# A change to a kernel

A Trainium2 kernel in raw Bass. Each change is traced through the code before it is run; then its result is given, and at the end why.

## The inputs

From the reference program:

~~~python
D_MODEL = 1024
BATCH = 1
SEQ = 256
DEPTH = 1
N_HEADS = 8
QK_NOPE_DIM = 64
QK_ROPE_DIM = 32
V_HEAD_DIM = 64
Q_LORA_RANK = 256
KV_LORA_RANK = 256
ROPE_THETA = 10000.0
ATTN_WIDTH = N_HEADS * V_HEAD_DIM
Q_BLOCK = 128
FOURIER_GROUPS = 8
FOURIER_GROUP_DIM = 64
FOURIER_WIDTH = FOURIER_GROUPS * FOURIER_GROUP_DIM
N_BRANCHES = 2
N_EXPERT_GROUPS = 4
EXPERTS_PER_GROUP = 8
N_EXPERTS = N_EXPERT_GROUPS * EXPERTS_PER_GROUP
TOP_K_INNER = 2
D_EXPERT = 256
N_ADA = 6
EPS = 1e-6
IN_SIZES = (Q_LORA_RANK, KV_LORA_RANK, QK_ROPE_DIM, FOURIER_WIDTH, N_BRANCHES * D_MODEL)
IN_SPLITS = tuple(int(v) for v in np.cumsum(IN_SIZES)[:-1])
IN_COLS = int(sum(IN_SIZES))
DEPTH_2 = 2
GRID_W = 64
CTX_LEN = 256
HEAD_DIM = 64
NA_HEADS = D_MODEL // 2 // HEAD_DIM
NA_WIN_ROWS = 8
NA_WIN_COLS = 16
DIFF_HEAD_DIM = 64
DIFF_V_DIM = 2 * DIFF_HEAD_DIM
DIFF_HEADS = D_MODEL // 2 // DIFF_V_DIM
NA_WIDTH = NA_HEADS * HEAD_DIM
DIFF_QK_WIDTH = DIFF_HEADS * 2 * DIFF_HEAD_DIM
N_MOD = 9
def setup_inputs(seed=0):
    out = dict(first_inputs(seed))
    for name, value in second_inputs(seed + 1).items():
        if name != "x":
            out[name + "_2"] = value
    return out
def setup_inputs(seed=0):
    import zlib
    import numpy as np
    out = dict(_drawn_inputs(seed))
    spreads = {}
    factors = {'g_norm_mix': 8.0,
     'g_q_lat': 8.0,
     'g_kv_lat': 8.0,
     'b_gates': 8.0,
     'g_norm_ffn': 2.821,
     'b_router_group': 6.133,
     'b_router_expert': 8.0,
     'na_rpb_2': 6.134}
    for name, (base, spread) in spreads.items():
        noise = np.random.default_rng([zlib.crc32(name.encode()), seed]).standard_normal(out[name].shape)
        drawn = base * np.exp(spread * noise) if base else spread * noise
        out[name] = __import__('jax').numpy.asarray(drawn.astype(out[name].dtype))
    for name, factor in factors.items():
        out[name] = (out[name] * factor).astype(out[name].dtype)
    return out
~~~

## The kernel

This version passes the check below. Parts that the changes do not touch are left out, as marked.

~~~python
import concourse.bass as bass
from concourse import mybir
from contextlib import ExitStack
import numpy as np
P = 128
D = 1024
KD = D // P
S = 256
TB = S // P
EPS = 1e-6
H1, NOPE, ROPE, VD = 8, 64, 32, 64
QKD = NOPE + ROPE
LORA = 256
KL = LORA // P
NG, NE8 = 4, 8
NEXP = NG * NE8
# ... lines 17 to 19 left out
NA_H, DF_H, HD = 8, 4, 64
# ... lines 21 to 24 left out
PAGE = 2048
SLOTS = 3
UNIT_PAGES = 3
# ... lines 28 to 45 left out
NPAGES = _n
G_AT = (7, 8, 9, 10, 11, 12, 13, 14)
UP_AT = {"uq": 4, "uk": 5, "uv": 6}
BR_AT = 15
MIX_ORDER = {**{at: PAGE_AT["win_g"] + q for q, at in enumerate(G_AT)}, **{UP_AT[_k]: PAGE_AT[_k] for _k in UP_AT},
             **{BR_AT + 2 * (_q % 2) + _q // 2: PAGE_AT["br"] + _q for _q in range(4)}}
assert sorted(MIX_ORDER) == sorted(MIX_ORDER.values()) == list(range(PAGE_AT["win_g"], PAGE_AT["wout"]))
MOD_AT, _n = {}, 0
for _name, _c in (("first", 8), ("gates", 13), ("moe", 25), ("ctx_ff", FF_UNITS), ("ff00", FF_UNITS),
                  ("mixer", 5), ("ff01", FF_UNITS), ("ff10", FF_UNITS), ("cin", 6), ("ff11", 3)):
    MOD_AT[_name] = _n
# ... lines 57 to 65 left out
MOE_PAGES = NEXP * UNIT_PAGES
GSLOTS = S // P + NG - 1
NUNIT = NEXP
# ... lines 69 to 75 stand in the diff
    f32, f32r, bf16, i32 = mybir.dt.float32, mybir.dt.float32r, mybir.dt.bfloat16, mybir.dt.int32
    ALU, ACT, AX = mybir.AluOpType, mybir.ActivationFunctionType, mybir.AxisListType
    ctx = ExitStack()
    with ctx:
        def sb(name, shape, dt=f32):
            return ctx.enter_context(nc.sbuf_tensor(name, shape, dt))
        sems = {}
        def sem(name):
            if name not in sems:
                sems[name] = ctx.enter_context(nc.semaphore(name))
            return sems[name]
        raw = sb("raw", [P, SLOTS, PAGE])
        with nc.sbuf_tensor("W6F", [P, 2 * SLOTS, PAGE], f32) as W6F:
            pass
        W6 = sb("W6", [P, 2 * SLOTS, PAGE], f32r)
        WH, WL = W6[:, 0:SLOTS, :], W6[:, SLOTS:2 * SLOTS, :]
        mraw = sb("mraw", [P, MSLOTS, PAGE])
        MACC = sb("MACC", [P, 2, 2, FU])
        HT = sb("HT", [P, KD, S])
# ... lines 95 to 101 stand in the diff
        YC2 = sb("YC2", [P, 2, KD, S], f32r)
        YCH, YCL = YC2[:, 0], YC2[:, 1]
        with nc.sbuf_tensor("XRR", [P, KD * S], f32r) as XRR:
            pass
        XR = sb("XR", [P, KD, S])
# ... lines 107 to 111 left out
        V = sb("V", [P, NVEC])
        CA = sb("CA", [P, KD, 3])
        EPSC = sb("EPSC", [P, 1])
# ... lines 115 to 120 stand in the diff
        ROTB = sb("ROTB", [P, P])
        WRT = sb("WRT", [P, KD, NG + NEXP])
        BRT = sb("BRT", [P, NG + NEXP])
# ... lines 124 to 126 left out
        DFTS = CTf[:, 0:1024].rearrange("p (t c n) -> p t c n", t=TB, c=2)
        DFTD = CTf[:, 1024:1280].rearrange("p (c n) -> p c n", c=2)
        WKR = CTf[:, 1280:1536].rearrange("p (k n) -> p k n", k=KD)
# ... lines 130 to 132 left out
        MASK = sb("MASK", [P, GRID])
        LAMT = sb("LAMT", [P, 8])
# ... lines 135 to 140 stand in the diff
        def reg(off, *dims, parts=P):
            n = int(np.prod(dims))
            v = R[0:parts, off:off + n]
            names = "abcd"[:len(dims)]
            if len(dims) == 1:
                return v
            return v.rearrange(f"p ({' '.join(names)}) -> p {' '.join(names)}",
                               **{names[i]: dims[i] for i in range(1, len(dims))})
        G = reg(0, 16, S)
        XS = reg(0, KD, S)
# ... lines 151 to 166 left out
        RW = reg(8192, 8, 80)
# ... lines 168 to 178 left out
        XRf = XR[:].rearrange("p k t -> p (k t)")
# ... lines 180 to 182 left out
        XG.append(tuple(RR[:, a * D:(a + 1) * D].rearrange("p (k n) -> p k n", k=KD) for a in range(2)))
        XG_OF = (0, 1, 2, 1, 0)
# ... lines 185 to 203 stand in the diff
        BY_POOL = [(u, part) for u in range(1, WHOLE) for part in range(2) if (u, part) not in BY_VECTOR]
        def low_done(u, part):
            if (u, part) in EARLY:
                return sem("expert_early_low"), EARLY.index((u, part)) + 1
            if (u, part) in BY_VECTOR:
# ... lines 209 to 215 stand in the diff
        P2 = reg(5120, 2, 2, 512)
        PROBA = reg(5120, 4, 512)
# ... lines 218 to 236 left out
        ACC, GU, MODB, MISC = (0, 1, 2, 3), (4, 5), 6, 7
# ... lines 238 to 245 left out
        def down_low(u):
            low = XRR if u % 2 else RR[:, 6144:6144 + PAGE]
            return [low[:, j * D:(j + 1) * D] for j in range(2)]
# ... lines 249 to 255 stand in the diff
            return PS[TURN if isinstance(i, int) and 0 <= m + 1 - MOD_AT["moe"] < 15 else MODB]
        slot = [sem(f"page_in_{i}") for i in range(SLOTS)]
        mslot = [sem(f"mod_page_in_{i}") for i in range(MSLOTS)]
        s_hi = sem("page_hi")
# ... lines 260 to 263 left out
        s_tile = sem("tile_done")
        s_fa = sem("act_read_tile")
        s_fd = sem("dve_read_tile")
        s_modev = sem("mod_taken")
# ... lines 268 to 271 left out
        s_gu, s_gsil, s_ghid, s_gturn, s_ght, s_gdown = (sem("expert_gate_up"), sem("expert_silu"), sem("expert_hid"),
                                                         sem("expert_turned"), sem("expert_hid_copied"), sem("expert_down"))
        s_os, s_osl, s_sct, s_scd = (sem("group_out_high"), sem("group_out_low"), sem("group_scattered"),
                                     sem("group_added"))
        s_em, s_gat, s_xh, s_xl, s_aux, s_auxd = (sem("group_onehot"), sem("group_gathered"), sem("group_hi"), sem("group_lo"),
# ... lines 277 to 287 left out
        def tile(name, n, banks, reader, page=None, own=None, free=None):
            for i in range(n):
                ends = page(i) if callable(page) else None if page is None else page + i
                if own is not None:
                    ready = own
                elif ends is None:
                    done[0] += 1
                    ready = (s_tile, done[0])
                else:
                    ready = (s_page, ends + 1)
                if free is not None:
                    rel = free(i)
                else:
                    freed[reader] += 1
                    rel = ({"act": s_fa, "dve": s_fd}[reader], freed[reader])
                b = banks[i % len(banks)]
                tiles[name, i] = (b, ready, rel)
                order.append((name, i))
        PA = {name: at - (MOE_PAGES if at > PAGE_AT["moe"] else 0) for name, at in PAGE_AT.items()}
        RPAGES = NPAGES - MOE_PAGES
        QA_AT, VA_AT = (PA["proj_a"] + 3, PA["proj_a"] + 4), (PA["proj_a"] + 2, PA["proj_a"] + 5)
        MID_ORDER = {**{QA_AT[_q]: PAGE_AT["proj_a"] + 4 + _q for _q in range(2)},
                     **{VA_AT[_q]: PAGE_AT["proj_a"] + 2 + _q for _q in range(2)}}
# ... lines 311 to 318 stand in the diff
        tile("rotk", 1, (2,), "dve")
        def query(h):
            tile(f"qh{h}", 1, ((0, 1)[h % 2],), "dve", page=UP_AT["uq"] if h == 3 else None)
# ... lines 322 to 345 left out
        for half in range(2):
            for kind in range(2):
                for q in (2 * half, 2 * half + 1):
                    tile(f"br{'af'[kind]}{q}", 1, ((2, 3), (4, 5))[kind][q % 2:q % 2 + 1], "dve",
                         page=BR_AT + 2 * half + kind if q % 2 else None)
# ... lines 351 to 420 left out
        prev_free, last = {}, {}
# ... lines 422 to 425 left out
        def bank(name, i=0):
            return PS[tiles[name, i][0]]
# ... lines 428 to 435 left out
        NORMS = [
# ... lines 437 to 451 left out
        def norm_tile(n, k):
            return FIRST_TILES[k] if n == 0 else XR[:, k, :]
        def norm_factor(n):
            return PS[MISC][:, S:2 * S] if n == 0 else RT[:, 0:S]
# ... lines 456 to 462 stand in the diff
        MID_NORM = {"ctx_ff": ((2, "ss3"), (6, "ss4")), "ff00": ((2, "ss5"),), "ff01": (), "ff10": (), "ff11": ()}
        ONE, BOTH = (1,), (1, 2)
        PASSES, _u = {}, 0
        for name, n, src, acc, parts in (
                ("ctx_ff", FF_UNITS, "yc", "acc_ctx", ((1, (ONE, BOTH)), (1, (BOTH, ONE)), (1, (ONE, BOTH)), (1, (BOTH, ONE)),
                                                            (2, (BOTH, BOTH)), (1, (ONE, BOTH)), (1, (ONE, ONE)),
                                                            (1, (BOTH, ONE)), (1, (BOTH, BOTH)), (1, (ONE, BOTH)))),
                ("ff00", FF_UNITS, "y", "acc_00", ((1, (ONE, ONE)), (1, (ONE, ONE)), (1, (ONE, ONE)), (1, (ONE, ONE)),
                                                          (FF_UNITS - 4, (ONE, ONE)))),
# ... lines 472 to 476 left out
        def units(eng, parts, unit, between=()):
# ... lines 478 to 493 left out
        def _(sp):
            def page(p, i=0):
                if p >= SLOTS:
                    sp.wait_ge(s_lo, i * 2 * UNIT_PAGES + (p + 1 - SLOTS))
                src = MIX_ORDER[p] if p in MIX_ORDER and isinstance(i, int) else \
                    MID_ORDER[p] if p in MID_ORDER and isinstance(i, int) else \
                    i * 2 * UNIT_PAGES + p + (MOE_PAGES if p >= PA["ctx_ff"] else 0)
                sp.dma_start(raw[:, p % SLOTS, :], pages[src]).then_inc(slot[p % SLOTS], 16)
            def mod_page(m, i=0):
                if m >= MSLOTS:
                    sp.wait_ge(s_macc, i * 2 + (m + 1 - MSLOTS))
                sp.dma_start(mraw[:, m % MSLOTS, :], mpages[mod_at(m) if isinstance(i, int) else i * 2 + m]).then_inc(mslot[m % MSLOTS], 16)
            for m in range(MOD_AT["gates"]):
                sp.dma_start(FIRST[m], mpages[m].rearrange("p (k n) -> p k n", k=KD)).then_inc(sem(f"first_in_{m}"), 16)
# ... lines 508 to 510 left out
            for p in range(1, PA["moe"]):
                if p == SLOTS - 1:
                    mod_page(8)
                    sp.wait_ge(sem("first_rows"), len(FIRST))
# ... lines 515 to 527 stand in the diff
                    mod_page(m)
            mod_page(MOD_AT["moe"])
            sp.wait_ge(sem("group_known"), 1)
# ... lines 531 to 535 left out
            def expert_page(u, part):
                return pages[first[u // NE8] + (UNIT_PAGES * (u % NE8) + part)]
            sp.wait_ge(s_lo, PA["ctx_ff"])
# ... lines 539 to 574 stand in the diff
                    for p in range(PA["proj_a"], PA["ff01"]):
                        page(p)
# ... lines 577 to 579 left out
                elif name == "cin":
                    for p in range(PA["cin"], PA["ff11"]):
                        page(p)
                        for m in {0: (0,), 4: (1,), 6: (2,), 8: (3,), 10: (4,), 12: (5,)}.get(p - PA["cin"], ()):
# ... lines 584 to 590 stand in the diff
                    units(sp, PASSES[name][5], unit)
        @block.gpsimd
        def _(pool):
            def rest(p, i=0):
                pool.wait_ge(s_hi, i * SLOTS + (p + 1))
                nc.gpsimd.tensor_tensor(WL[:, p % SLOTS, :], raw[:, p % SLOTS, :], WH[:, p % SLOTS, :].bitcast(f32),
                                        ALU.subtract).then_inc(s_lo, 1)
# ... lines 598 to 613 left out
            parts = []
# ... lines 615 to 642 left out
            for u in range(1, WHOLE):
# ... lines 644 to 649 left out
                if u - 1 in SPLIT_DOWN:
                    pool.wait_ge(sem("expert_down_high"), u - 1)
                    for j in range(2):
# ... lines 653 to 667 stand in the diff
                norm_low_page(n)
                at = behind
            ring(at, RPAGES - at)
        @block.tensor
        def _(pe):
# ... lines 673 to 681 left out
            def arrived(p, i=0):
                pe.wait_ge(s_lo, i * 2 * UNIT_PAGES + (p + 1))
# ... lines 684 to 686 left out
            def mod_product(m, i=0, nv=1):
                pe.wait_ge(s_macc, i * 2 + (m + 1))
                if m:
                    pe.wait_ge(s_modev, i * 2 + m)
# ... lines 691 to 706 left out
            def norm_groups(n):
                ps = opened(pe, f"ss{n}")
                pe.wait_ge(s_sq, NCH * (n + 1))
                for k in range(KD):
                    rows = slice(GW * (k % NG4), GW * (k % NG4 + 1))
                    last = mm(ps[rows, 0:S], ONES[:, 0:GW], XR[:, k, :], start=(k < NG4), stop=(k >= KD - NG4),
                              skip_group_check=True)
# ... lines 714 to 880 left out
            pe.wait_ge(sem("in_small"), 16 * N_SMALL)
# ... lines 882 to 895 stand in the diff
            ps = opened(pe, "rotk")
            pe.wait_ge(sem("kr_sin"), 1)
            mm(ps[NOPE:QKD, 0:S], ROTA[NOPE:QKD, NOPE:QKD], KS[NOPE:QKD, :], start=True, stop=True).then_inc(s_tile, 1)
            def gate(q):
                linear(G_AT[q], opened(pe, f"g{q}"), Y)
            def up_query(t):
# ... lines 902 to 907 left out
                last.then_inc(s_tile if t < 3 else s_page, 1)
            def up_key(t):
# ... lines 910 to 915 left out
                last.then_inc(s_tile if t < 1 else s_page, 1)
# ... lines 917 to 944 left out
            def scores1(h):
# ... lines 946 to 951 left out
                last.then_inc(s_tile, 1)
            def turn1(h):
# ... lines 954 to 959 left out
                last.then_inc(s_tile, 1)
            def pv1(pair):
                ps = opened(pe, f"o{pair}")
                pe.wait_ge(sem("pt1"), 2 * pair + 2)
                for kb in range(TB):
                    for side in range(2):
                        h = 2 * pair + side
                        last = mm(ps[VD * side:VD * (side + 1), 0:S], V1[:, kb, h * VD:(h + 1) * VD], PT1[:, side, kb, :],
                                  start=(kb == 0), stop=(kb == TB - 1), skip_group_check=True)
                last.then_inc(sem("o1_done"), 1)
# ... lines 970 to 975 stand in the diff
                        for q in range(2):
                            last = mm(ps[:, q * S:(q + 1) * S], FT[:, 2 * fp + q, tb * P:(tb + 1) * P],
                                      DFTD[:].rearrange("p c n -> p (c n)"), start=True, stop=True)
                        last.then_inc(s_tile, 1)
# ... lines 980 to 988 left out
            for t in range(2):
# ... lines 990 to 995 left out
                last.then_inc(s_tile, 1)
# ... lines 997 to 1024 left out
            def logits():
                ps = opened(pe, "rt")
                for k in range(KD):
                    pe.wait_ge(s_yf, KD + k + 1)
                    last = mm(ps[0:NG + NEXP, 0:S], WRT[:, k, :], XS[:, k, :], start=(k == 0), stop=(k == KD - 1),
                              skip_group_check=True)
                last.then_inc(s_tile, 1)
            def turn_logits():
# ... lines 1033 to 1036 left out
                last.then_inc(s_tile, 1)
# ... lines 1038 to 1051 left out
            def gather(j, r):
                ps = PS[gather_bank(j, r)]
                if r == 0:
# ... lines 1055 to 1064 stand in the diff
                for k in range(4):
                    for t in range(TB):
                        last = mm(ps[:, k * P:k * P + m], YT[:, t, (4 * r + k) * P:(4 * r + k + 1) * P], EM[j % 2][:, t, 0:m],
                                  start=(t == 0), stop=(t == TB - 1), skip_group_check=True)
                last.then_inc(s_gat, 1)
            def aux(j):
                ps = PS[aux_bank(j)]
                if j == LAST:
                    pe.wait_ge(sem("last_tokens"), 2)
                elif j > 2:
                    pe.wait_ge(s_xl, 2 * j + 2)
                elif j == 2:
                    pe.wait_ge(s_auxd, 2)
                elif j == 0:
                    pe.wait_ge(sem("comb"), 1)
                for t in range(TB):
                    nc.tensor.transpose(ps[:, t * P:(t + 1) * P], EM[j % 2][:, t, :], IDENT[:])
                for t in range(TB):
                    last = mm(ps[:, S:S + NE8], EM[j % 2][:, t, :], CW8[:, t, :], start=(t == 0), stop=(t == TB - 1),
                              skip_group_check=True)
                last.then_inc(s_aux, 1)
            def to_tokens(ps, slots, r):
                for b in range(2):
                    k = 2 * r + b
                    for j in slots:
                        for part in OS[j]:
                            last = mm(ps[:, b * S:(b + 1) * S], part[:, k * P:(k + 1) * P], ET[:, j % 3, :],
                                      start=(j == slots[0] and part is OS[j][0]), stop=(j == slots[-1] and part is OS[j][1]),
                                      skip_group_check=True)
                return last
            def scatter(g, r):
                slots = (0, 1) if g == 0 else (g + 1,)
                if r == 0:
                    pe.wait_ge(s_osl, 2 * (slots[-1] + 1))
                    pe.wait_ge(s_auxd, 2 * (g + 3))
                else:
                    pe.wait_ge(s_scd, 4 * g + r)
                to_tokens(PS[SPARE], slots, r).then_inc(s_sct, 1)
            def last_scatter():
                for r in range(4):
                    if r % 2 == 0:
                        pe.wait_ge(s_osl, 2 * (GSLOTS - 1) + r // 2 + 1)
                    to_tokens(opened(pe, "acc_moe", r), (GSLOTS - 1,), r).then_inc(s_tile, 1)
# ... lines 1108 to 1114 stand in the diff
                    pe.wait_ge(s_ghid, t - 1)
                    if u == WHOLE:
# ... lines 1117 to 1123 stand in the diff
            def gate_up(t, half):
                if JOBS[t][1] == LAST:
# ... lines 1126 to 1143 left out
                for part in range(2):
                    pe.wait_ge(*low_done(u, part))
# ... lines 1146 to 1174 left out
            def down(t):
# ... lines 1176 to 1183 left out
                if u in SPLIT_DOWN:
# ... lines 1185 to 1187 left out
                    for j in range(2):
                        for n in range(2):
# ... lines 1190 to 1192 left out
                            last = mm(o, HTH[:, j, :], wl[j][:, cols], start=False, stop=(u % NE8 == NE8 - 1 and j == 1),
                                      skip_group_check=True)
# ... lines 1195 to 1197 left out
                if slot_j == LAST:
                    for n in range(2):
                        for j in range(2):
                            half = slice(HALF * j, HALF * (j + 1))
                            last = mm(PS[out_banks(slot_j)[n]][half, :], HTT[:, 0, half],
                                      w[:, j * D + n * 512:j * D + n * 512 + 512], start=(u == WHOLE), stop=(u == NUNIT - 1),
                                      skip_group_check=True)
# ... lines 1205 to 1224 left out
            for t in range(NJOB):
# ... lines 1226 to 1238 left out
                if j > 1 and 1 <= e <= 4:
                    scatter(j - 2, e - 1)
# ... lines 1241 to 1251 stand in the diff
                if t == NJOB - 3:
                    norm_total(2)
            turn_hid(NJOB - 1)
            down(NJOB - 1)
            def mid_norm(name, u, n):
                pe.wait_ge(s_modev, MOD_AT[name] + u - 1)
# ... lines 1258 to 1263 left out
            linear(PA["proj_a"], opened(pe, "kac0"), YC, inc=False, ready=lambda k: y_ready(5, k),
                   behind=lambda: norm_groups(6)).then_inc(s_tile, 1)
            norm_total(6)
            linear(PA["proj_a"] + 1, opened(pe, "kac1"), YC, inc=False).then_inc(s_tile, 1)
# ... lines 1268 to 1290 left out
            for a in range(NA_N + 3):
                if a < NA_N:
# ... lines 1293 to 1298 left out
                    for side in range(2):
                        rows = slice(HD * side, HD * (side + 1))
# ... lines 1301 to 1439 left out
        def _(act):
# ... lines 1441 to 1498 left out
            def after(p):
                while at[0] <= min(p + SLOTS, cap[0]):
                    split(at[0])
                    at[0] += 1
# ... lines 1503 to 1546 left out
            def start_half(p, half):
                cols = slice(half * PAGE // 2, (half + 1) * PAGE // 2)
                act.wait_ge(slot[p], 16)
                f(WH[:, p, cols], raw[:, p, cols], ACT.Copy).then_inc(s_hi if half else sem("start_half_high"), 1)
# ... lines 1551 to 1565 left out
            for k in range(KD):
                f(XS[:, k, :], FIRST_TILES[k], ACT.Identity, bias=MODT[:, ADA + k, 0:1]).then_inc(s_xs, 1)
# ... lines 1568 to 1570 left out
            f(CSA, ANG, ACT.Sin).then_inc(sem("csa"), 1)
# ... lines 1572 to 1580 stand in the diff
            after(PA["win_f"])
            after(PA["win_f"] + 1)
# ... lines 1583 to 1623 left out
            def gathered_hi(j, r):
                act.wait_ge(s_gat, 2 * j + r + 1)
                ps = PS[gather_bank(j, r)]
                rows = ps[:, :].rearrange("p (k n) -> p k n", k=4)
                if j == LAST:
                    f(XWHOLE[:, 4 * r:4 * r + 4, :], rows[:, :, 0:HALF], ACT.Copy).then_inc(sem("last_tokens"), 1)
                    return
                f(XGH[j][:, 4 * r:4 * r + 4, :], rows, ACT.Copy).then_inc(s_xh, 1)
# ... lines 1632 to 1670 left out
            for t in range(NJOB):
# ... lines 1672 to 1675 left out
                act.wait_ge(s_gu, t + 1)
# ... lines 1677 to 1692 left out
                    expert_split(u + 2, 1)
                if j > 1 and e == 0:
# ... lines 1695 to 1717 stand in the diff
            after(PA["ctx_ff"] - 1)
            out_copy(GSLOTS - 1)
# ... lines 1720 to 1724 left out
            for dst, src in ((BT0, small["bt"][:, 0:BTN]), (BT1, small["bt"][:, BTN:]), (CSB, small["csb"]),
                             (ROTB[:], small["rotb"])):
                act.dma_start(dst, src).then_inc(sem("in_mid"), 16)
# ... lines 1728 to 1817 left out
        def _(dve):
# ... lines 1819 to 1962 left out
            v.tensor_copy(MODT[:, 0:16, 0], first_mods).then_inc(s_modev, len(FIRST))
            v.scalar_tensor_tensor(out=NA_[:], in0=first_mods[:, 8:16], scalar=1.0, in1=vec("g_mix", 0, KD),
                                   op0=ALU.add, op1=ALU.mult).then_inc(sem("norm_gain"), 1)
            dve.wait_ge(s_modev, MOD_AT["gates"])
            dve.wait_ge(sem("norm_gain"), 1)
            norm_tiles(0, range(KD + 2))
# ... lines 1969 to 1974 stand in the diff
            free(v.tensor_tensor(KS[NOPE:QKD, :], ps, CSA[NOPE:QKD, 1, :], ALU.mult), "kr")
            dve.wait_ge(*tiles["kr", 0][2])
            v.memset(ST[:, 28:29], 0.0).then_inc(sem("kr_sin"), 1)
            dve.wait_ge(*tiles["sslat", 0][2])
# ... lines 1979 to 2035 left out
            def max1(h):
                ps = filled(dve, f"s{h}")
                c = 4 * (h % 2)
                v.tensor_reduce(ST[:, c:c + 2], two(ps), AX.X, ALU.max, negate=True).then_inc(sem("mx1"), 1)
# ... lines 2040 to 2046 left out
            for h in range(H1 + 4):
# ... lines 2048 to 2053 left out
                        free(v.tensor_copy(U2[:, tb, :, fp * S:(fp + 1) * S].rearrange("p c (q n) -> p q c n", q=2),
                                           ps[:, :].rearrange("p (q c n) -> p q c n", q=2, c=2)), "fd", t)
# ... lines 2056 to 2062 stand in the diff
                    dve.wait_ge(sem("lam_dot"), 1)
                if h >= 4:
# ... lines 2065 to 2082 left out
            dve.wait_ge(s_modev, 12)
# ... lines 2084 to 2153 left out
            link(v.tensor_scalar(gid, gid, -float(NE8 * UNIT_PAGES), float(PAGE_AT["moe"] + NG * NE8 * UNIT_PAGES), ALU.mult, ALU.add))
# ... lines 2155 to 2162 left out
            def onehot(j):
                at = here if j else dest
                if j > 1:
                    dve.wait_ge(s_aux, j - 1)
                if j:
                    link(v.tensor_scalar(here, dest, -float(P * j), None, ALU.add))
                for t in range(TB):
                    if j == LAST:
                        last = v.tensor_scalar(EM[j % 2][:, t, :].rearrange("p (a n) -> p a n", a=2),
                                               IOTA[:, 0:HALF].unsqueeze(1).broadcast_to([P, 2, HALF]), at[:, t:t + 1], None,
                                               ALU.is_equal)
                        continue
                    last = v.tensor_scalar(EM[j % 2][:, t, :], IOTA, at[:, t:t + 1], None, ALU.is_equal)
                last.then_inc(s_em, 1)
# ... lines 2177 to 2192 left out
            w1, w2, gp = RW[:, 6, 10:12], RW[:, 6, 12:14], RW[:, 6, 14:16]
# ... lines 2194 to 2199 left out
            link(v.tensor_tensor(w2, w2, gp, ALU.mult))
            link(v.tensor_tensor(oh1, oh1, over(w1, NE8), ALU.mult))
# ... lines 2202 to 2209 stand in the diff
                v.tensor_tensor(XGL[j][:, k, :], ps[:, :].rearrange("p (k n) -> p k n", k=4),
                                XGH[j][:, k, :].bitcast(f32), ALU.subtract).then_inc(s_xl, 1)
            def aux_copy(j):
                dve.wait_ge(s_aux, j + 1)
                ps = PS[aux_bank(j)]
                v.tensor_copy(ET[:, j % 3, :], ps[:, 0:S]).then_inc(s_auxd, 1)
                v.tensor_copy(CWS[:, j, :], ps[:, S:S + NE8]).then_inc(s_auxd, 1)
            def add_tokens(g, r):
# ... lines 2218 to 2222 left out
                last.then_inc(s_scd, 1)
# ... lines 2224 to 2258 left out
            for t in range(NJOB):
# ... lines 2260 to 2291 left out
                if j > 1 and 1 <= e <= 4:
# ... lines 2293 to 2305 stand in the diff
                    norm_head(2)
                if t == NJOB - 2:
# ... lines 2308 to 2320 left out
            dve.wait_ge(sem("in_mid"), 16 * N_MID)
# ... lines 2322 to 2494 left out
    def put(name, x, at=0, width=PAGE):
# ... lines 2496 to 2513 left out
    moe = np.concatenate([_ff_pages(a["w_expert_gate"][0, e], a["w_expert_up"][0, e], a["w_expert_down"][0, e])
                          for e in range(NEXP)])
# ... lines 2516 to 2556 left out
    dftd = np.zeros((P, 2, P), f32)
# ... lines 2558 to 2562 left out
    dfts = (np.stack([np.cos(th), -np.sin(th)], axis=1) * norm).astype(f32)
    dfts = dfts.reshape(TB, P, 2, S).transpose(1, 0, 2, 3)
# ... lines 2565 to 2577 left out
    wrt = np.concatenate([a["w_router_group"][0], a["w_router_expert"][0].reshape(D, NEXP)], axis=1)
    wrt = wrt.reshape(KD, P, NG + NEXP).transpose(1, 0, 2)
# ... lines 2580 to 2593 left out
~~~

## The check

Each version is built for the chip and then run in the instruction-level simulator with its race detector on. The run must end, and the outputs must be finite and agree with the reference within bounds. A version can fail by a data race, a semaphore race, a deadlock, NaN or inf, wrong values, a read of memory that it has not written, or a refusal by the build. The simulator fills memory that was never written with NaN and refuses most reads of bytes that still belong to an earlier tile. The race detector takes semaphore waits and drains, with what follows from them, as order. Queue order serves between TensorE's matmuls and transposes, except in the row-tile case below; on another engine it does not order a compute instruction's write after an earlier compute instruction's read, whatever the distance. It also counts as data races, when nothing orders them, two engines on one PSUM bank and 32-partition quadrant, reads included; two matmuls from different row tiles of one tiling mode into one bank and quadrant; and two Pool instructions in which different Q7 cores both read or both write the same 16 partitions, the cores being counted from each operand's start partition. A wait on an engine's compute instruction covers its earlier compute instructions. Most reads of SBUF or PSUM bytes last written under another tensor's name are refused, padding included.

## Change 1, to the kernel above

~~~diff
--- before.py
+++ after.py
@@ -69,7 +69,7 @@
 JOBS = [(_u, _j) for _u in range(NE8) for _j in range(2)] + [(_u, 1 + _u // NE8) for _u in range(NE8, NUNIT)]
 NJOB = len(JOBS)
 DONE_AT = {_u: _t for _t, (_u, _j) in enumerate(JOBS)}
-MOD_JOBS = list(range(1, 16)) + list(range(17, 37, 2))
+MOD_JOBS = list(range(1, 16)) + [17, 18, 19, 21, 22, 23, 25, 26, 27, 29]
 assert len(MOD_JOBS) == MOD_AT["ctx_ff"] - MOD_AT["moe"]
 assert MOD_AT["ctx_ff"] + 6 == (MOD0 + 40) // 2 and 2 * MOD_AT["ff11"] >= MOD1 + 64
 def build(nc, pages, mpages, acts, vecs, mbias, small):
@@ -95,7 +95,8 @@
         with nc.sbuf_tensor("CTR", [P, KD * S], f32r) as CTR:
             pass
         CT = sb("CT", [P, KD, S])
-        with nc.sbuf_tensor("YHF", [P, KD * S], f32) as YHF:
+        with nc.sbuf_tensor("YHF", [P, KD * S], f32) as YHF, nc.sbuf_tensor("YLF", [P, KD * S], f32) as YLF, \
+                nc.sbuf_tensor("YC2F", [P, 2, KD * S], f32) as YC2F:
             pass
         YH = sb("YH", [P, KD, S], f32r)
         YL = sb("YL", [P, KD, S], f32r)
@@ -115,6 +116,8 @@
         ONES = sb("ONES", [P, P])
         SIL = sb("SIL", [P, 2, S])
         MSK = sb("MSK", [P, S])
+        with nc.sbuf_tensor("HHF", [P, 2 * S], f32) as HHF:
+            pass
         HH = sb("HH", [P, 2, S], f32r)
         HL = sb("HL", [P, 2, S], f32r)
         IDENT = sb("IDENT", [P, P])
@@ -135,6 +138,8 @@
         LAMV = MSK[:].rearrange("p (a b) -> p a b", a=4)
         ST = sb("ST", [P, 32])
         S1 = sb("S1", [P, 2, DF_H * TB])
+        STACK = sb("STACK", [P, ROPE])
+        NROPE = P // ROPE
         with nc.sbuf_tensor("RR", [P, 11008], f32r) as RR:
             pass
         R = sb("R", [P, 11008])
@@ -185,19 +190,27 @@
         XGH, XGL = ([XG[a][i] for a in XG_OF] for i in range(2))
         EARLY = [(0, 0), (0, 1)]
         LAST, WHOLE, HALF = GSLOTS - 1, NUNIT - NE8, P // 2
-        XWHOLE = YHF[:, 0:D // 2].rearrange("p (k n) -> p k n", k=KD)
-        RING = [raw[:, i, :] for i in range(SLOTS)] + [W6F[:, i, :] for i in (0, 1, 3, 4, 2, 5)]
-        RING_BEHIND = {3 + i: WHOLE - 2 + (page > 3) for i, page in enumerate((0, 1, 3, 4, 2, 5))}
+        XWHOLE = HHF[:].rearrange("p (k n) -> p k n", k=KD)
+        RING_BUFFER = {"yt": [reg(4096, PAGE)], "xg2": [reg(0, PAGE)], "xg0": [YHF[:, 0:D], YLF[:, 0:D]],
+                       "yc0": [YC2F[:, 0, :]], "yc1": [YC2F[:, 1, :]],
+                       **{f"raw{i}": [raw[:, i, :]] for i in range(SLOTS)}, **{f"w{i}": [W6F[:, i, :]] for i in range(2 * SLOTS)}}
+        RING = ("xg2", "xg0", "yt", "raw0", "raw1", "raw2", "w0", "w3", "yc0", "yc1", "w1", "w4", "w2", "w5", "xg2", "xg0")
+        RING_BEHIND = {0: WHOLE - NE8 - 1, 1: NE8 - 1, 6: WHOLE - 2, 7: WHOLE - 2, 8: WHOLE - 1, 9: WHOLE - 1, 10: WHOLE - 2,
+                       11: WHOLE - 1, 12: WHOLE - 2, 13: WHOLE - 1, 14: WHOLE, 15: WHOLE}
         def ring_page(u, part):
             return 2 * (u - WHOLE) + part
+        def ring_columns(u, part, k):
+            halves = RING_BUFFER[RING[ring_page(u, part)]]
+            if len(halves) == 1:
+                return halves[0][:, k * S:(k + 1) * S]
+            return halves[k // 4][:, (k % 4) * S:(k % 4 + 1) * S]
         def expert_raw(u, part):
-            if u >= WHOLE:
-                return RING[ring_page(u, part) % len(RING)]
             return raw[:, (2 * u + part) % SLOTS, :]
         def expert_in(u, part):
             if u >= WHOLE:
                 n = ring_page(u, part)
-                return sem(f"expert_ring_in_{n % len(RING)}"), 16 * (n // len(RING) + 1)
+                name = RING[n]
+                return sem(f"expert_ring_in_{name}"), 16 * len(RING_BUFFER[name]) * (RING[:n + 1].count(name))
             n = 2 * u + part
             return sem(f"expert_page_in_{n % SLOTS}"), 16 * (n // SLOTS + 1)
         BY_VECTOR = [(u, 1) for u in range(NE8 + 2, WHOLE, 2)]
@@ -209,7 +222,7 @@
                 return sem("expert_vector_low"), BY_VECTOR.index((u, part)) + 1
             return s_mlo, BY_POOL.index((u, part)) + 1
         def down_page(u):
-            return reg(6144, PAGE) if u % 2 == 0 else XRf if u < 3 * NE8 else reg(4096, PAGE)
+            return reg(6144, PAGE) if u % 2 == 0 else XRf if u < WHOLE + 2 else reg(4096, PAGE)
         QA = reg(0, 4, S)
         KA = reg(1024, 4, 2 * S)
         VA = reg(3072, NKT, 512)
@@ -249,7 +262,7 @@
         def out_banks(j):
             return (5, 6) if j == 1 else (0, 1)
         def gather_bank(j, r):
-            return {(0, 1): 3, (1, 0): 1, (1, 1): 0, (2, 1): 6}.get((j, r), 5)
+            return {(0, 1): 3, (1, 0): 1, (1, 1): 0, (2, 1): 6, (4, 0): MODB}.get((j, r), 5)
         def aux_bank(j):
             return (TURN, 6, TURN, 5, 5)[j]
         def mod_bank(m, i=0):
@@ -311,8 +324,8 @@
         def sums(name, page):
             tile(name, 4, ACC, "dve", page=lambda i: page if i == 3 else None)
         tile("ss0", 1, (5,), "act")
+        tile("sslat", 1, (5,), "act")
         tile("kr", 1, (2,), "dve")
-        tile("sslat", 1, (5,), "act")
         tile("q", 1, (0,), "dve", PA["win_q"])
         tile("kv", 1, (1,), "dve", PA["win_kv"])
         tile("f", 2, (3, 4), "dve", PA["win_f"])
@@ -456,7 +469,7 @@
         FIRST_OF = {"moe": 1, "ctx_ff": 2, "ff00": 4, "ff01": 7, "ff10": 8, "ff11": 10}
         TAIL = {"ff01": 8, "ff10": 9, "ff11": 11}
         SPLITS = [sum(1 for x in NORMS[:n] if x[1] in OPERANDS) for n in range(len(NORMS) + 1)]
-        N_SMALL, N_MID = 10, 4
+        N_SMALL, N_TABLES, N_MID = 3, 7, 4
         GROUPED = (0, 2, 3, 4, 5, 6)
         TOTAL_IN = {("ctx_ff", 2): 3, ("ctx_ff", 6): 4, ("ff00", 2): 5}
         CAST_BEHIND = {at: n for at, n in TOTAL_IN.items() if NORMS[n][1] in OPERANDS}
@@ -515,13 +528,14 @@
                     sp.dma_start(WKR, small["wkr"]).then_inc(sem("in_small"), 16)
                     sp.dma_start(ROTA, small["rota"]).then_inc(sem("in_small"), 16)
                 page(p)
-                if p == SLOTS - 1:
-                    for dst, src in ((IDENT[:], small["ident"]),
-                                     (DFTD, small["dftd"]), (DFTS, small["dfts"]), (WRT[:], small["wrt"]),
+                if p == SLOTS + 2:
+                    for dst, src in ((DFTD, small["dftd"]), (DFTS, small["dfts"]), (WRT[:], small["wrt"]),
                                      (BRT[:], small["brt"].partition_broadcast(P)), (MASK[:], small["mask"]),
                                      (REV[:], small["rev"].partition_broadcast(P)),
                                      (LAMV, small["lam"].partition_broadcast(P))):
-                        sp.dma_start(dst, src).then_inc(sem("in_small"), 16)
+                        sp.dma_start(dst, src).then_inc(sem("in_tables"), 16)
+                if p == SLOTS - 1:
+                    sp.dma_start(IDENT[:], small["ident"]).then_inc(sem("in_small"), 16)
                     sp.dma_start(MB[:, 16:NMOD, :], mbias[:, 16:NMOD, :]).then_inc(sem("in_mb_rest"), 16)
                     mod_page(9)
                 for m in MODS_BEHIND.get(p, ()):
@@ -539,36 +553,55 @@
             def expert_pages(u):
                 for part in range(2):
                     n = 2 * u + part
-                    if u >= WHOLE and ring_page(u, part) in RING_BEHIND:
-                        sp.wait_ge(s_gu, DONE_AT[RING_BEHIND[ring_page(u, part)]] + 1)
-                    elif u >= WHOLE and ring_page(u, part) >= len(RING):
-                        sp.wait_ge(s_gu, DONE_AT[WHOLE + (ring_page(u, part) - len(RING)) // 2] + 1)
-                    elif n >= SLOTS:
+                    if n >= SLOTS:
                         sp.wait_ge(*low_done((n - SLOTS) // 2, (n - SLOTS) % 2))
                     sp.dma_start(expert_raw(u, part), expert_page(u, part)).then_inc(expert_in(u, part)[0], 16)
+            def ring_in(*ns):
+                for n in ns:
+                    u, part = WHOLE + n // 2, n % 2
+                    if n in RING_BEHIND:
+                        sp.wait_ge(s_gu, DONE_AT[RING_BEHIND[n]] + 1)
+                    elif RING[n] == "yt":
+                        sp.wait_ge(s_gat, 2 * GSLOTS)
+                    else:
+                        sp.wait_ge(*low_done(WHOLE - 2 + (n - 2) // 2, (n - 2) % 2))
+                    parts = RING_BUFFER[RING[n]]
+                    size = PAGE // len(parts)
+                    for q, out in enumerate(parts):
+                        sp.dma_start(out, expert_page(u, part)[:, q * size:(q + 1) * size]).then_inc(expert_in(u, part)[0], 16)
             def expert_down(u):
                 if u > 1:
                     sp.wait_ge(s_gdown, DONE_AT[u - 2] + 1)
                 sp.dma_start(down_page(u), expert_page(u, 2)).then_inc(sem(f"expert_down_in_{u % 2}"), 16)
+            RING_EARLY = {9: 1, 17: 0, 20: 2, WHOLE - 1: 3}
             expert_pages(0)
-            for u in range(NUNIT):
-                if u < WHOLE:
+            for u in range(WHOLE):
+                if u < WHOLE - 1:
                     expert_pages(u + 1)
-                if u == WHOLE:
-                    expert_pages(u + 1)
-                if WHOLE <= u < NUNIT - 2:
-                    expert_pages(u + 2)
                 if u == 0:
                     first += [group_page(j) for j in range(1, NG)]
-                if u == NUNIT - 1:
-                    sp.wait_ge(s_gu, DONE_AT[NUNIT - 3] + 1)
-                    page(PA["ctx_ff"])
-                    page(PA["ctx_ff"] + 1)
+                if u in RING_EARLY:
+                    ring_in(RING_EARLY[u])
                 expert_down(u)
                 if u:
                     for t in range(NJOB):
                         if JOBS[t][0] == u and t in MOD_JOBS:
                             mod_page(MOD_AT["moe"] + MOD_JOBS.index(t))
+            ring_in(4, 5, 6, 7)
+            expert_down(WHOLE)
+            ring_in(8, 9)
+            expert_down(WHOLE + 1)
+            ring_in(10, 11, 12, 13)
+            expert_down(WHOLE + 2)
+            ring_in(14, 15)
+            expert_down(WHOLE + 3)
+            sp.wait_ge(s_gu, DONE_AT[WHOLE + 2] + 1)
+            page(PA["ctx_ff"])
+            page(PA["ctx_ff"] + 1)
+            expert_down(WHOLE + 4)
+            page(PA["ctx_ff"] + 2)
+            for u in range(WHOLE + 5, NUNIT):
+                expert_down(u)
             for name in ("ctx_ff", "ff00", "mixer", "ff01", "ff10", "cin", "ff11"):
                 if name == "mixer":
                     behind = {PA["proj_a"] + 1: 0, PA["proj_a"] + 2: 1, PA["proj_b"] + 1: 2, PA["proj_b"] + 3: 3}
@@ -584,7 +617,7 @@
                             mod_page(MOD_AT["cin"] + m)
                 else:
                     def unit(u, i, vectors, name=name):
-                        for q in range(2 if name == "ctx_ff" and u == 0 else 0, UNIT_PAGES):
+                        for q in range(SLOTS if name == "ctx_ff" and u == 0 else 0, UNIT_PAGES):
                             page(PA[name] + UNIT_PAGES * u + q, i)
                         if vectors and MOD_AT[name] + u < NMODP:
                             mod_page(MOD_AT[name] + u, i)
@@ -653,15 +686,15 @@
                         last = p_.tensor_tensor(down_low(u - 1)[j], down_page(u - 1)[:, j * D:(j + 1) * D],
                                                 down_high(u - 1)[j].bitcast(f32), ALU.subtract)
                     last.then_inc(sem("expert_down_low"), 1)
-            pool.wait_ge(s_gu, DONE_AT[NUNIT - 4] + 1)
-            rest(PA["ctx_ff"])
-            pool.wait_ge(s_gu, NJOB)
+            for q in range(SLOTS):
+                pool.wait_ge(s_gu, DONE_AT[WHOLE + (RING.index(f"w{SLOTS + q}") // 2)] + 1)
+                rest(PA["ctx_ff"] + q)
             def norm_low_page(n):
                 hi, lo = OPERANDS[NORMS[n][1]]
                 pool.wait_ge(s_yf, KD * (n + 1))
                 p_.tensor_tensor(lo[:].rearrange("p k n -> p (k n)"), XR[:].rearrange("p k n -> p (k n)"),
                                  hi[:].rearrange("p k n -> p (k n)").bitcast(f32), ALU.subtract).then_inc(s_y, KD)
-            at = PA["ctx_ff"] + 1
+            at = PA["ctx_ff"] + SLOTS
             for (name, u), n in CAST_BEHIND.items():
                 behind = PASSES[name][0] + UNIT_PAGES * (u + 1) + SLOTS + 1
                 ring(at, behind - at)
@@ -882,14 +915,20 @@
             pe.wait_ge(s_xs, KD)
             ps = opened(pe, "kr")
             for k in range(KD):
-                last = mm(ps[NOPE:QKD, 0:S], WKR[:, k, :], XS[:, k, :], start=(k == 0), stop=(k == KD - 1))
-            last.then_inc(s_tile, 1)
+                rows = slice(ROPE * (k % NROPE), ROPE * (k % NROPE + 1))
+                last = mm(ps[rows, 0:S], WKR[:, k, :], XS[:, k, :], start=(k < NROPE), stop=(k >= KD - NROPE),
+                          skip_group_check=True)
+            last.then_inc(sem("kr_groups"), 1)
             ps = opened(pe, "sslat")
             pe.wait_ge(sem("lat_sq"), 2)
             for t in range(2):
                 for k in range(KL):
                     last = mm(ps[:, t * S:(t + 1) * S], ONES[:], XR[:, t * KL + k, :], start=(k == 0), stop=(k == KL - 1))
             last.then_inc(s_tile, 1)
+            pe.wait_ge(sem("kr_copied"), 1)
+            pe.wait_ge(sem("stacked"), 1)
+            mm(bank("kr")[NOPE:QKD, 0:S], STACK[:], XR[:, KD - 1, :], start=True, stop=True, skip_group_check=True)\
+                .then_inc(s_tile, 1)
             mod_product(9)
             linear(PA["win_f"], opened(pe, "f", 0), Y)
             linear(PA["win_f"] + 1, opened(pe, "f", 1), Y)
@@ -970,6 +1009,7 @@
             for h in range(H1 + 3):
                 if h == 2:
                     pe.wait_ge(s_fd, tiles["f", 1][2][1])
+                    pe.wait_ge(sem("in_tables"), 16 * N_TABLES)
                     for t in range(4):
                         tb, fp = t // 2, t % 2
                         ps = opened(pe, "fd", t)
@@ -1055,10 +1095,12 @@
                     pe.wait_ge(s_em, j + 1)
                     if j == 2:
                         pe.wait_ge(s_auxd, 4)
-                    if j > 2:
-                        pe.wait_ge(s_scd, 4 * (j - 2))
+                    if j == 3:
+                        pe.wait_ge(s_scd, 4)
+                    if j == LAST:
+                        pe.wait_ge(s_modev, MOD_AT["moe"] + len([t for t in MOD_JOBS if DONE_AT[2 * NE8] > t]) - 1)
                 elif j == LAST:
-                    pe.wait_ge(sem("last_tokens"), 1)
+                    pe.wait_ge(s_auxd, 2 * LAST)
                 elif j > 2:
                     pe.wait_ge(s_xl, 2 * j + 1)
                 m = HALF if j == LAST else P
@@ -1108,7 +1150,6 @@
             def gate_up_whole(t, half):
                 u, j = JOBS[t]
                 ps = PS[GATE_UP[t % 2]]
-                w = [expert_raw(u, part).rearrange("p (k n) -> p k n", k=KD) for part in range(2)]
                 if half == 0:
                     for part in range(2):
                         pe.wait_ge(*expert_in(u, part))
@@ -1117,7 +1158,7 @@
                         pe.wait_ge(sem("last_tokens"), 2)
                 for k in range(6) if half == 0 else range(6, KD):
                     for part in range(2):
-                        last = mm(ps[HALF * part:HALF * (part + 1), 0:S], XWHOLE[:, k, :], w[part][:, k, :],
+                        last = mm(ps[HALF * part:HALF * (part + 1), 0:S], XWHOLE[:, k, :], ring_columns(u, part, k),
                                   start=(k == 0), stop=(k == KD - 1), skip_group_check=True)
                 if half:
                     last.then_inc(s_gu, 1)
@@ -1241,11 +1282,16 @@
                 if t in MOD_JOBS:
                     k = MOD_JOBS.index(t)
                     mod_product(MOD_AT["moe"] + k - 1, 0, 1 if k < MOE_ADA else 2)
-                if 1 < j < GSLOTS - 1:
-                    if e in (5, 6):
-                        gather(j + 1, e - 5)
-                    elif e == 7:
-                        aux(j + 1)
+                if j == 2 and e in (5, 6):
+                    gather(j + 1, e - 5)
+                elif j == 2 and e == 7:
+                    aux(j + 1)
+                elif j == 3 and e == 0:
+                    gather(LAST, 0)
+                    gather(LAST, 1)
+                    pe.wait_ge(sem("last_tokens"), 2)
+                elif j == 3 and e == 7:
+                    aux(LAST)
                 if t == NJOB - 4:
                     pe.wait_ge(s_macc, MOD_AT["ctx_ff"])
                     norm_groups(2)
@@ -1572,9 +1618,11 @@
             act.wait_ge(s_y, KD)
             ps = filled(act, "q")
             f(XR[:, 0:KL, :], ps[:, :].rearrange("p (a t) -> p a t", a=2), ACT.Square).then_inc(sem("lat_sq"), 1)
-            after(PA["win_q"])
             ps = filled(act, "kv")
             f(XR[:, KL:2 * KL, :], ps[:, :].rearrange("p (a t) -> p a t", a=2), ACT.Square).then_inc(sem("lat_sq"), 1)
+            after(PA["win_q"])
+            act.wait_ge(sem("kr_groups"), 1)
+            f(XR[:, KD - 1, :], bank("kr")[:, 0:S], ACT.Copy).then_inc(sem("kr_copied"), 1)
             ps = filled(act, "sslat")
             free(f(RT[:, :], ps[:, :], ACT.Sqrt, bias=EPSC[:, 0:1], scale=1.0 / LORA), "sslat")
             after(PA["win_kv"])
@@ -1695,23 +1743,27 @@
                     if j == 2:
                         out_copy(0)
                     out_copy(j - 1)
-                if 1 < j < GSLOTS - 1 and e in (5, 6):
+                if j == 2 and e in (5, 6):
                     gathered_hi(j + 1, e - 5)
+                if j == 3 and e == 0:
+                    gathered_hi(LAST, 0)
+                    gathered_hi(LAST, 1)
                 if t == 30:
                     act.wait_ge(s_sct, 4)
                     act.dma_start(CT[:], acts[1]).then_inc(sem("in_ctx"), 16)
                 if t == NJOB - 5:
                     act.wait_ge(sem("in_ctx"), 16)
-                    act.wait_ge(s_gdown, 32)
+                    act.wait_ge(s_gdown, DONE_AT[WHOLE + 1] + 1)
                     norm_squares(2)
                 if t == NJOB - 4:
                     norm_groups_copy(2)
                 if t == NJOB - 3:
                     norm_root(2)
+                    cap[0] = RPAGES - 1
+                    after(PA["ctx_ff"] - SLOTS)
                 if t == NJOB - 2:
                     norm_scaled(2, range(0, 3))
-                    cap[0] = RPAGES - 1
-                    after(PA["ctx_ff"] - SLOTS)
+                    after(PA["ctx_ff"] - SLOTS + 1)
                 if t == NJOB - 1:
                     norm_scaled(2, range(3, KD))
             hid_copy(NJOB - 1)
@@ -1969,6 +2021,9 @@
             mod_sum(8, (0,))
             dve.wait_ge(sem("in_mb_rest"), 16)
             mod_step(9, (0,))
+            dve.wait_ge(sem("in_small"), 16 * N_SMALL)
+            v.tensor_reduce(STACK[:], IDENT[:].rearrange("p (j n) -> p n j", j=NROPE), AX.X, ALU.add)\
+                .then_inc(sem("stacked"), 1)
             dve.wait_ge(sem("csa"), 1)
             ps = filled(dve, "kr")[NOPE:QKD, 0:S]
             v.tensor_tensor(QK[NOPE:QKD, 8, :], ps, CSA[NOPE:QKD, 0, :], ALU.mult).then_inc(sem("kr_cos"), 1)
@@ -2056,7 +2111,7 @@
                 if 1 <= h <= H1:
                     norm1(h - 1)
                 if h == H1:
-                    dve.wait_ge(sem("in_small"), 16 * N_SMALL)
+                    dve.wait_ge(sem("in_tables"), 16 * N_TABLES)
                     for t in range(2):
                         link(v.tensor_tensor(LAMV[:, 2 * t, :], LAMV[:, 2 * t, :], LAMV[:, 2 * t + 1, :], ALU.mult))
                     v.tensor_reduce(LAMT[:, 0:2], LAMV[:, 0:4:2, :], AX.X, ALU.add).then_inc(sem("lam_dot"), 1)
@@ -2202,8 +2257,6 @@
             link(v.tensor_tensor(oh2, oh2, over(w2, NE8), ALU.mult))
             v.tensor_tensor(oh1, oh1, oh2, ALU.add).then_inc(sem("comb"), 1)
             def gathered_lo(j, r):
-                if j == LAST:
-                    return
                 dve.wait_ge(s_xh, 2 * j + r + 1)
                 ps = PS[gather_bank(j, r)]
                 k = slice(4 * r, 4 * r + 4)
@@ -2293,13 +2346,15 @@
                     if e == 1 and j == 2:
                         dve.wait_ge(s_modev, (ADA + 48) // 2)
                     add_tokens(j - 2, e - 1)
-                if 1 < j < GSLOTS - 1:
-                    if e == 4:
-                        onehot(j + 1)
-                    elif e in (5, 6):
-                        gathered_lo(j + 1, e - 5)
-                    elif e == 7:
-                        aux_copy(j + 1)
+                if j == 2 and e == 4:
+                    onehot(j + 1)
+                elif j == 2 and e in (5, 6):
+                    gathered_lo(j + 1, e - 5)
+                elif j == 2 and e == 7:
+                    aux_copy(j + 1)
+                    onehot(LAST)
+                elif j == 3 and e == 7:
+                    aux_copy(LAST)
                 if j > 1 and (u + 2, 1) in BY_VECTOR:
                     expert_low(u + 2, 1)
                 if t == NJOB - 3:
~~~

### Trace

1. Hunks in order.
 - MOD_JOBS: the last ten module jobs become 17, 18, 19, 21, 22, 23, 25, 26, 27, 29.
 - YLF, YC2F and HHF: f32 names over YL, YC2 and HH. STACK [128,32] is new.
 - XWHOLE moves to HHF. RING becomes 16 names with new RING_BEHIND, ring_columns and expert_in.
 - down_page: odd u uses XRf below 26, otherwise reg(4096).
 - gather_bank(4,0) becomes MODB (6).
 - The tiles sslat and kr swap order. N_SMALL becomes 3, with a new count N_TABLES of 7.
 - SP: tables move to p == 5; ring_in, RING_EARLY and three early ctx_ff pages are added.
 - Pool: three `rest` calls behind gate/up jobs.
 - PE: kr in four row groups plus a STACK product; the gather of LAST moves to unit 16; gate_up_whole uses ring_columns.
 - Act: kr copy, gather of LAST at t = 24, norm wait 34, ctx_ff splits starting at t = 37.
 - DVE: STACK reduce, table wait, onehot(LAST) at unit 15, aux_copy(LAST) at unit 23.

2. Constants. GSLOTS = 256/128 + 3 = 5, LAST = 4, WHOLE = 24. Jobs 0 to 15 are units 0 to 7 twice; unit u ≥ 8 is job u + 8. So DONE_AT[24] = 32, DONE_AT[30] = 38, NJOB = 40.

3. Aliases. YH, YL and YC2 are allocated in succession, and YHF, YLF and YC2F nest in that order with equal sizes, so they cover the same bytes. HHF has 512 columns, as HH does, and XWHOLE is 8 x 64. Whether HH is used by units 16 to 23 stands in left-out lines.

4. kr. `rows = slice(ROPE * (k % NROPE), ...)` puts k = 0..3 and 4..7 on rows 0, 32, 64 and 96, with start for k < 4. Act copies the bank after `kr_groups`. STACK sums four 32-column blocks of IDENT, so STACK.T times the copy adds the four groups. The second product overwrites rows 64:96 after `kr_copied`. Squares occupy XR 0..3 and the copy XR 7. s_tile order is sslat, then kr, as in the tile list. in_small counts WKR, ROTA and IDENT: three. in_tables counts seven DMAs. This closes.

5. Module jobs. There are 15 + 10 = 25 entries. MOD_AT["moe"] = 8 + 13 = 21 after first is counted, and ctx_ff = 46: 25, as the assertion asks. The last job, 29, is unit 21, inside SP's `range(WHOLE)`; k = 0 is issued by `mod_page(MOD_AT["moe"])`. All pages are issued.

6. gather(LAST, 0) writes bank 6, which k ≥ 15 also uses. It waits s_modev 21 + 21 - 1 = 41; k = 20 at t = 23 is m = 40, so 41 covers it. The product at t = 25 follows `pe.wait_ge(sem("last_tokens"), 2)`, hence Act's read of bank 6. r = 1 on bank 5 waits s_auxd 8, which is four aux copies. s_gat values 9 and 10 match gathered_hi's 2*4 + r + 1. Where DVE takes m = 40 is left out.

7. Early ring pages. Page 0 (xg2, slot 2) waits unit 15; page 1 (xg0, slot 0) waits unit 7; page 2 (yt) waits s_gat 10. Page 3 (raw0) waits low_done(22,1): n = 45, 45 % 3 = 0. Pages 4 and 5 wait (23,0) and (23,1): n = 46 and 47, slots 1 and 2. The reuses at 14 and 15 wait unit 24, the readers of pages 0 and 1. The semaphore count for xg0 is 32 per use, with two DMAs. These close.

8. Later ring pages and deadlock. Units and buffers: 27 w0/w3, 28 yc0/yc1, 29 w1/w4, 30 w2/w5, 31 xg2/xg0. SP waits s_gu 31, s_gdown 31, s_gu 32, s_gdown 32, then s_gdown 33, s_gu 33, s_gdown 34, s_gu 35. Each names work whose pages were issued earlier. w2 comes after a wait on unit 23. No cycle is visible.

9. down_page. u = 25 lands in XRf, and norm_squares(2) now waits s_gdown DONE_AT[25] + 1 = 34. u = 27 lands in reg(4096) after s_gdown 34, when page 2's reader, unit 25, is done. This closes.

10. Hand-over of W6 to ctx_ff. Pool: `for q in range(SLOTS)` waits the reader of `w{SLOTS + q}` and calls `rest(PA["ctx_ff"] + q)`, which writes `WL[:, p % SLOTS, :]`. The wait matches only if PA["ctx_ff"] % 3 == 0. Is it?

11. The printed old version decides this. Its RING was raw0..2, w0, w1, w3, w4, w2, w5, nine entries. Pages 12 to 15 wrapped onto w0, w1, w3, w4, for units 30, 30, 31, 31. w2 (page 7) ended with unit 27 and w5 (page 8) with unit 28. Old Pool ran `rest(PA["ctx_ff"])` after `s_gu, DONE_AT[NUNIT - 4] + 1`, unit 28, with Act's split at t = 38 known only to follow job 38. With remainder 0 or 1 that write would hit w3 or w4, still to be read by unit 31 in job 39, and the passing kernel would race. Only slot 2, w5, is free then. So PA["ctx_ff"] % 3 == 2. The old wait `s_gu, NJOB` before the next pages fits. A count agrees as support: br occupies 15 to 18, so wout starts at 19; a 1024 x 1024 wout fills four 128 x 2048 pages, 19 to 22, so `PA["ctx_ff"]` is 23, remainder 2.

12. New Act at t = 37: `after(PA["ctx_ff"] - SLOTS)` reaches split(ctx_ff), writing the high part of slot 2, w2. Act has passed `act.wait_ge(s_gu, t + 1)` = 38, jobs 0 to 37, the last being unit 29. Ring page 12 is w2 and belongs to unit 30 part 0, read by gate_up_whole in job 38. Does norm work at t = 37 order it? norm_total(2) is issued by PE in its iteration 37, before job 38's products, so its result does not cover them. The page arrival does not either: page(ctx_ff) follows only s_gu 35. The body of split is left out, but it serves mixer-style pages, and no printed increment between job 37 and job 38 could tell it that unit 30 is finished.

13. Pool repeats it. For q = 0 it waits index("w3") = 7, unit 27, s_gu 36, then s_hi from that split, and writes WL slot 2, w5. Ring page 13 is w5, unit 30 part 1, also read in job 38. Nothing printed orders Pool's write after that read. For q = 1 it targets w3 (unit 27) after unit 29, and for q = 2 w4 (unit 29) after unit 30: both safe. The offset by one slot breaks q = 0 only.

14. Other reuse. Raw slots: ctx_ff pages 0, 1 and 2 land in raw2, raw0 and raw1, last read by units 26, 25 and 26; SP waited s_gu 35, unit 26. Safe. YC2 is read by unit 28, job 36, and norm_scaled at t = 38 comes later. Safe.

15. Weighing. Two unordered pairs on SBUF remain: Act's write of w2 and Pool's write of w5, each against PE's reads in job 38. They are missing orders on every schedule, so the race detector should report a data race before any comparison of values; garbled weights for unit 30 would be the later symptom. Left-out lines around split and HH hold the remaining doubt. The forecast is a data race.

Verdict before the run: it fails with a data race (chance of passing: 13 in 100).

### Result

The version failed with a data race.

~~~text
RaceCondition: Single-core race (core 0)
WRITE(W6) without proper synchronization with prior op READ(W6F) which is PE instruction #2770, but this WRITE is only synchronized with PE instructions through #2769.
Prior Instruction I-5265 :  PE Matmult wait:S[expert_hid]>=37 out=[dt.float32@bank2_set:[[512, 64], [1, 256]]] in=[dt.float32@W6F_set+4096:[[12288, 128], [1, 256]], dt.float32@HHF_set:[[512, 128], [1, 64]]] start_tensor_calc=True stop_tensor_calc=False tile_size=(128, 64) tile_position=(0, 0) 
Current Instruction I-14295 : ACT Activation wait:S[page_in_2]>=128 out=[dt.float32r@W6_set+4096:[[12288, 128], [1, 2048]]] in=[dt.float32@raw_set+4096:[[6144, 128], [1, 2048]], 0, 1, 0] func=ActivationFunctionType.Copy  update:S[page_hi]++1
~~~

## Trying a fix

Steps 12 and 13 found this. Act instruction I-14295 splits ctx_ff into `W6_set+4096`, slot 2, while PE #2770 reads the same bytes as `w2` for unit 30 in job 38; Act is ordered only through #2769. Step 13's Pool write of `w5` shares the fault.

~~~diff
--- before.py
+++ after.py
@@ -195,6 +195,6 @@
                        "yc0": [YC2F[:, 0, :]], "yc1": [YC2F[:, 1, :]],
                        **{f"raw{i}": [raw[:, i, :]] for i in range(SLOTS)}, **{f"w{i}": [W6F[:, i, :]] for i in range(2 * SLOTS)}}
-        RING = ("xg2", "xg0", "yt", "raw0", "raw1", "raw2", "w0", "w3", "yc0", "yc1", "w1", "w4", "w2", "w5", "xg2", "xg0")
-        RING_BEHIND = {0: WHOLE - NE8 - 1, 1: NE8 - 1, 6: WHOLE - 2, 7: WHOLE - 2, 8: WHOLE - 1, 9: WHOLE - 1, 10: WHOLE - 2,
+        RING = ("xg2", "xg0", "yt", "raw0", "raw1", "raw2", "w2", "w5", "yc0", "yc1", "w0", "w3", "w1", "w4", "xg2", "xg0")
+        RING_BEHIND = {0: WHOLE - NE8 - 1, 1: NE8 - 1, 6: WHOLE - 1, 7: WHOLE - 1, 8: WHOLE - 1, 9: WHOLE - 1, 10: WHOLE - 2,
                        11: WHOLE - 1, 12: WHOLE - 2, 13: WHOLE - 1, 14: WHOLE, 15: WHOLE}
         def ring_page(u, part):
@@ -588,9 +588,9 @@
                         if JOBS[t][0] == u and t in MOD_JOBS:
                             mod_page(MOD_AT["moe"] + MOD_JOBS.index(t))
-            ring_in(4, 5, 6, 7)
+            ring_in(4, 5)
             expert_down(WHOLE)
-            ring_in(8, 9)
+            ring_in(6)
             expert_down(WHOLE + 1)
-            ring_in(10, 11, 12, 13)
+            ring_in(7, 8, 9, 10, 11, 12, 13)
             expert_down(WHOLE + 2)
             ring_in(14, 15)
@@ -688,5 +688,5 @@
                     last.then_inc(sem("expert_down_low"), 1)
             for q in range(SLOTS):
-                pool.wait_ge(s_gu, DONE_AT[WHOLE + (RING.index(f"w{SLOTS + q}") // 2)] + 1)
+                pool.wait_ge(s_gu, DONE_AT[WHOLE + (RING.index(f"w{SLOTS + (PA['ctx_ff'] + q) % SLOTS}") // 2)] + 1)
                 rest(PA["ctx_ff"] + q)
             def norm_low_page(n):
~~~

The ctx_ff slots 2, 0, 1 now match ring pairs last read by units 27, 29 and 30, so the splits at t = 37, t = 38 and after the loop follow those reads, and Pool picks the same pairs. Page 6 now waits for unit 23 and s_gdown 31, page 7 also for s_gdown 32, as the passing kernel did for w2 and w5. No wait needs a later page. Left-out readers, or a second hidden fault in the large change, remain the risk. Chance of passing: 72 in 100.

The patched version passed the check.

The run confirms the new pairing of slots and readers; the patched version was not run on a chip. The new order of `RING`, with Pool's matching line, cures the fault: each split of ctx_ff and each Pool write now follows the last reader of its slot. The patch also places loads later in SP's queue: page 6 waits for unit 23, and page 7 and the yc0 and yc1 loads follow `expert_down(WHOLE + 1)`. The waits of pages 6 and 7 copy the passing kernel's for w2 and w5. Whether w2 and w5 need them rests on left-out lines, where their readers before the ring stand. No run tested Pool's line alone.

## Why change 1 failed

The deciding rule is in the check's text and in the Trainium skill's overview, "Trainium Architecture — The Big Picture": engines run in parallel, and a write by one engine to bytes that another engine reads needs a semaphore order between the two. A wait on s_gu covers a slot only if it reaches that slot's last reader. In the passing kernel w2 was page 7, read by unit 27 in job 35, and w5 was page 8, read by unit 28 in job 36, while Act's first ctx_ff split came at t = 38. A chip would be at risk too, since no semaphore stops the overwriting of weights that unit 30 still needs (not run on a chip).

The trace in hindsight. The forecast was right. Step 12 decided it, resting on the remainder in step 11, which was inferred from the old ring with the wout page count as support; the message confirms slot 2. Step 12 also rested on left-out lines of split, and the message settles that Act was ordered only as far as the matmul before the racing one. Step 13's second fault, on w5, holds in the printed code, but no message names it. In the patched version w5 belongs to unit 27, and Pool waits for the reader of the slot it writes. Step 3 left HH's other use open; the patched version keeps HHF and passed.

To carry over. When a ring of borrowed buffers is reordered or its successor's first writes come earlier, compute the slot of each of the successor's pages by its real remainder and check that each write is ordered after the last reader of that very slot.
